# A change to a kernel

A Trainium2 kernel in raw Bass. Each change is traced through the code before it is run; then its result is given, and at the end why.

## The inputs

From the reference program:

~~~python
D_MODEL = 1024
BATCH = 1
SEQ = 512
DEPTH = 2
GRID_W = 64
CTX_LEN = 256
N_MIXERS = 2
N_FNET_LAYERS = (DEPTH + 1) // 2
N_RWKV_LAYERS = DEPTH // 2
N_VRES_LAYERS = N_RWKV_LAYERS - 1
FNET_GROUPS = 4
FNET_GROUP_DIM = D_MODEL // FNET_GROUPS
HEAD_SIZE = 64
N_HEADS = D_MODEL // HEAD_SIZE
D_DECAY_LORA = 64
D_AAA_LORA = 64
D_MV_LORA = 32
D_GATE_LORA = 128
N_DIRS = 2
N_EXPERTS = 16
D_EXPERT = 1024
CAPACITY_FACTOR = 2
NORM_EPS = 1e-6
LNX_EPS = 64e-5
HEAD_DIM = 64
N_GROUP_HEADS = 4
GROUP_WIDTH = N_GROUP_HEADS * HEAD_DIM
MIX_WIDTH = 4 * GROUP_WIDTH
MLA_Q_RANK = 256
MLA_KV_RANK = 128
MLA_NOPE = 64
MLA_ROPE = 32
MLA_V = 64
SWA_KV_HEADS = 2
SWA_WINDOW = 128
IDX_HEADS = 8
IDX_DIM = 32
DSA_TOPK = 256
FOX_HEADS = 4
D_FF = 4 * D_MODEL
ROPE_THETA = 10000.0
Q_BLOCK = 128
EPS = 1e-6
IN_WIDTH = sum(IN_SPLITS)
_drawn_inputs = setup_inputs
def setup_inputs(seed=0):
    out = dict(first_inputs(seed))
    for name, value in second_inputs(seed + 1).items():
        if name != "x":
            out[name + "_2"] = value
    return out
def setup_inputs(seed=0):
    import zlib
    import numpy as np
    out = dict(_drawn_inputs(seed))
    spreads = {}
    factors = {'ada_b': 3.033,
     'fnet_bo': 7.535,
     'rw_w1': 3.38,
     'rw_w2': 3.361,
     'rw_lnx_b': 8.0,
     'mla_q_norm_2': 8.0,
     'mla_kv_norm_2': 5.794,
     'swa_sinks_2': 8.0,
     'fox_b_f_2': 3.88}
    for name, (base, spread) in spreads.items():
        noise = np.random.default_rng([zlib.crc32(name.encode()), seed]).standard_normal(out[name].shape)
        drawn = base * np.exp(spread * noise) if base else spread * noise
        out[name] = __import__('jax').numpy.asarray(drawn.astype(out[name].dtype))
    for name, factor in factors.items():
        out[name] = (out[name] * factor).astype(out[name].dtype)
    return out
~~~

## The kernel

This version passes the check below. Parts that the changes do not touch are left out, as marked.

~~~python
import concourse.bass as bass
from concourse import mybir
from contextlib import ExitStack, contextmanager
import itertools
import math
import numpy as np
D = 1024
KT = D // 128
NX, NC = 512, 256
NE = 16
CAPX, CAPC = 2 * NX // NE, 2 * NC // NE
FILL = CAPX + CAPC
HALF = 512
RING = 3
ADA_SLABS, FNET_SLABS, EXPERT_SLABS, RWKV_SLABS, LAYER_SLABS = 12, 3, 6, 9, 24
# ... lines 16 to 20 left out
HEADS = 4
# ... lines 22 to 26 left out
_n = 0
# ... lines 28 to 33 left out
_n = 0
# ... lines 35 to 42 left out
_n = 0
# ... lines 44 to 48 left out
FN = {}
_n = 0
for _name, _w in [("C", 2 * 129), ("S", 2 * 128), ("cx", 2 * 257), ("cc", 129), ("sx", 2 * 255), ("sc", 127), ("alt", 386), ("w128", 1024)]:
    FN[_name] = (_n, _n + _w)
# ... lines 53 to 163 left out
AT_BANK, AT_FREE = {}, {}
# ... lines 165 to 180 left out
        self.order, self.last = order, 0
    def next(self, *name):
        at = place_in(self.order, name)
        n, self.last = at - self.last, at
        assert n > 0, name
        return n
    def one(self, *name):
        n = self.next(*name)
        assert n == 1, name
        return n
    def rest(self):
        n, self.last = len(self.order) - self.last, 0
# ... lines 193 to 197 left out
    def at(self, more=0):
# ... lines 199 to 211 left out
}
XS_BANK = {"xs0": 2, "xs1": 3, "xsc0": 0, "xsc1": 1}
# ... lines 214 to 222 stand in the diff
    True: {
        "g0x": (4, "dve", "ys0", 1), "g0c": (5, "dve", "ys0", 1), "u0x": (2, "dve", "sc1", 1), "u0c": (3, "dve", "sc1", 1),
# ... lines 225 to 244 left out
class Side:
# ... lines 246 to 250 left out
        self.first = False
    def add(self, name):
        self.t[name].n += 1
        return 1
# ... lines 255 to 270 left out
    def slot(self):
        name = self.source()
        return self.t[name].n % RING + (RING if name == "more" else 0)
    def landed(self):
        turn = self.t[self.source()]
        v = 16 * (turn.n // RING + 1)
        for i, per in turn.loops:
            v = i * (16 * per // RING) + v
        return v
    def next_slab(self):
        at = self.slot()
        self.t[self.source()].n += 1
        return (self.K.first_ring if self.first else self.K.ring)[at]
    @contextmanager
    def loop(self, name, turns):
        first = {k: t.n for k, t in self.t.items()}
# ... lines 287 to 297 left out
def build(nc, slabs_d, vecs_d, tabs1_d, tabs2_d, aux_d, lora_d, x_d, ctx_d, out_d, kv_d):
# ... lines 299 to 303 left out
    with stack:
        def sb(name, shape):
            return stack.enter_context(nc.sbuf_tensor(name, shape, f32))
        def sem(name):
            return stack.enter_context(nc.semaphore(name))
        ring = [sb(f"ring{s}", [128, KT, HALF]) for s in range(RING)]
        resx, resc = sb("resx", [128, KT, NX]), sb("resc", [128, KT, NC])
        hx, hc = sb("hx", [128, KT, NX]), sb("hc", [128, KT, NC])
        vecs, tabs1 = sb("vecs_sb", [128, NVEC]), sb("tabs1_sb", [128, NTAB1])
        mod = sb("mod", [128, 2, 6, KT, 2])
# ... lines 314 to 316 left out
        work = sb("work", [128, WORK])
        PB = stack.enter_context(nc.psum_tensor("bank", [128, 8, 512], f32))
        P = [PB[:, i, :] for i in range(8)]
        slab_loaded = [sem(f"slab_loaded{s}") for s in range(2 * RING)]
# ... lines 321 to 324 left out
        norm_dve, norm_act, norm_pe, norm_pool = (sem(n) for n in ("norm_dve", "norm_act", "norm_pe", "norm_pool"))
# ... lines 326 to 333 left out
        ad_pe, ad_dve, ad_act, x_loaded, context_loaded, waves_loaded = (sem(n) for n in ("ad_pe", "ad_dve", "ad_act", "x_loaded", "context_loaded", "waves_loaded"))
        rt_pe, rt_dve, rt_act, places_loaded = (sem(n) for n in ("rt_pe", "rt_dve", "rt_act", "places_loaded"))
        xs_filled, xs_drained, xs_drained_act = (sem(n) for n in ("xs_filled", "xs_drained", "xs_drained_act"))
        slab_used, filled, drained, fed, mix_used = (sem(n) for n in ("slab_used", "filled", "drained", "fed", "mix_used"))
        asked, answered, tables_loaded, aux_loaded, stored = (sem(n) for n in ("asked", "answered", "tables_loaded", "aux_loaded", "stored"))
# ... lines 339 to 341 left out
        def vec(name):
            return vecs[:, VEC[name][0]:VEC[name][1]]
# ... lines 344 to 353 left out
        def flat(t):
            return t[:, :, :].rearrange("p a b -> p (a b)")
        ident, ones, headones = tab("ident"), tab("ones"), tab("headones")
# ... lines 357 to 361 left out
        rwp = vec("rwp").rearrange("p (q j) -> p q j", q=KT + 1)
        router = vec("router").rearrange("p (l k e) -> p l k e", l=2, k=KT)
        layer2 = vec("layer2").rearrange("p (l j) -> p l j", l=2)
        segx = (resx, hx, NX, 0)
        segc = (resc, hc, NC, 1)
        sqx, sqc = cut(work, 0, KT, NX), cut(work, KT * NX, KT, NC)
        rstd = cut(work, KT * (NX + NC), NX + NC)
# ... lines 369 to 376 stand in the diff
        AO, o = cut(work, o, 3, 4 * 128), o + 12 * 128
# ... lines 378 to 381 left out
        w128, o = cut(work, o, D), o + D
        assert o <= 16384
        ux, uc = cut(work, 16384, KT, NX), cut(work, 16384 + KT * NX, KT, NC)
        wsum = [cut(work, 16384 + 4096 * q, 8, HALF) for q in range(2)]
        o = 16384 + 8192
        nyq, o = cut(work, o, KT, 2), o + 2 * KT
        ghalf, o = cut(work, o, KT, 2), o + 2 * KT
        ngate, o = cut(work, o, KT, 2), o + 2 * KT
# ... lines 390 to 399 left out
        slot, o = cut(work, o, 768), o + 768
# ... lines 401 to 412 left out
        index = stack.enter_context(nc.sbuf_tensor("index", [128, 2], mybir.dt.uint32))
# ... lines 414 to 418 left out
        token_places = flat(pickx)
        best, best_place = slot[0:48, 0:CAPX], slot[0:48, CAPX:2 * CAPX]
        places_x, gates_x, places_c, gates_c = (slot[:, 2 * CAPX + NE // 2 * q:2 * CAPX + NE // 2 * (q + 1)] for q in range(4))
        before = KT * (NX + NC) + NX + NC
        wide_router, before = cut(work, before, 2, KT, 32), before + 2 * KT * 32
        logit_shift, before = cut(work, before, 6, NE), before + 6 * NE
        less_shift, before = work[0:NE, before:before + 2], before + 2
        token_root, before = cut(work, before, 6), before + 6
        assert before <= 8192
        expert_strips = expert_rows
        sums_d = kv_d[1, 0:KT].rearrange("q p t -> (q p t)").rearrange("(n d) -> n d", d=D)
        all_rows_d = kv_d[:, :].rearrange("l q p t -> (l q p t)").rearrange("(n d) -> n d", d=D)
        sum_rows = htok[:, 2:6, :]
        assert o - 2 * D <= WORK - RING * KT * HALF
        xsTc = cut(left, 0, KT, 2 * CAPC)
        gactc, hidc = cut(expert_rows, 0, 2, HALF // 2), expert_rows[:, HALF:HALF + HALF // 2]
        hidTc, o = cut(work, o, KT, 2 * CAPC), o + KT * 2 * CAPC
        putc, o = cut(work, o, NC), o + NC
        ysc, o = cut(work, o, 2, HALF // 2), o + HALF
# ... lines 438 to 442 left out
        K.ring = ring + [cut(work, WORK - (RING - q) * KT * HALF, KT, HALF) for q in range(RING)]
# ... lines 444 to 529 left out
        S, o = cut(work, o, HEADS, NX), o + HEADS * NX
# ... lines 531 to 567 left out
        spread, o = cut(tabs1, o, 256), o + 256
# ... lines 569 to 604 left out
        def ex_count(order, l, i, name, first=0):
# ... lines 606 to 616 left out
        def rt_done(engine, name):
            order, count = {"pe": (RT_PE, rt_pe), "dve": (RT_DVE, rt_dve), "act": (RT_ACT, rt_act)}[engine]
            return count, place_in(order, (name,))
# ... lines 620 to 650 left out
        def level_banks(kind, g):
            b = {"H": (0, 4), "HT": (2, 6), "last": (2, 0)}[kind][g]
# ... lines 653 to 656 left out
        FIRST_PRE = (P[6], P[7]), (P[4], P[5])
        lv_dve, lv_act, lv_pool = (sem(n) for n in ("lv_dve", "lv_act", "lv_pool"))
# ... lines 659 to 669 stand in the diff
                at = n % (2 * RING)
                sp.dma_start(K.ring[at].rearrange("p a b -> p (a b)") if at >= RING else flat(ring[at]), slabs_d[first]).then_inc(slab_loaded[at], 16)
            def load_first(n, first):
                at = (n - ADA_SLABS - FNET_SLABS) % (2 * RING)
                sp.dma_start(K.first_ring[at].rearrange("p a b -> p (a b)") if at > RING else flat(K.first_ring[at]), slabs_d[first]).then_inc(slab_loaded[at], 16)
            def single(first, last, apart):
                for n in range(first, last):
                    sp.wait_ge(slab_used, n + 1 - apart)
                    load(n + RING)
            def experts(l, first, apart):
                others = {1: ("act", "g0"), 3: ("dve", "hid0"), 5: ("act", "g1"), 7: ("dve", "hid1"), 10: ("dve", "ys0"), 11: ("dve", "ys1")}
                def pair(i, last=False):
                    by_pe = 0
                    for q in range(12):
# ... lines 684 to 689 left out
                        else:
                            by_pe += 1
                            sp.wait_ge(slab_used, i * 6 + (first - apart + by_pe))
# ... lines 693 to 697 left out
                pair(NE // 2 - 1, True)
            for n in range(RING):
                load(n)
            e0 = ADA_SLABS + FNET_SLABS + LATE_SLABS
            m0 = e0 + NE * EXPERT_SLABS
            r0 = m0 + LATEST_SLABS
            e1 = r0 + RWKV_SLABS
# ... lines 705 to 724 stand in the diff
            sp.wait_ge(*rt_done("dve", "rows"))
            sp.dma_start(token_places, tabs1_d[:, TAB1["places"][0]:TAB1["places"][1]]).then_inc(places_loaded, 16)
            for n in range(f0, e0):
                sp.wait_ge(slab_used, n + 1)
                if n == f0 + RING:
                    sp.wait_ge(gathered, 32)
                load_first(n + 2 * RING, n + 2 * RING)
# ... lines 732 to 760 left out
            sp.wait_ge(slab_used, r0 + 7 - 48)
# ... lines 762 to 771 left out
        def _(pe):
# ... lines 773 to 793 left out
            def kept_warm(b, n, width=512):
                for _ in range(n):
                    pe.matmul(b[:, 0:width], ident, tabs1[:, 0:width], start=True, stop=True)
# ... lines 797 to 807 left out
            def dense(segs, first=None, again=None):
                pe.wait_ge(slab_loaded[me.slot()], me.landed())
# ... lines 810 to 820 left out
                pe.drain().then_inc(slab_used, 1)
# ... lines 822 to 827 left out
            ad = Steps(AD_PE)
            pe.wait_ge(tables_loaded, 32)
            def ada_slab(n):
                pe.wait_ge(slab_loaded[me.slot()], me.landed())
                w = me.next_slab()
                q = n % 4
                for k in range(KT):
                    for g in range(4):
                        m = mm(P[7][32 * g:32 * g + 32, 128 * q:128 * q + 128], cs[:, k, :], w[:, k, 128 * g:128 * g + 128], k, KT)
                if q == 3:
                    m.then_inc(ad_pe, ad.one("summed", n // 4))
                pe.drain().then_inc(slab_used, 1)
            def ada_turned(g):
                pe.wait_ge(*ad_done("act", "copied", g))
                if g:
                    pe.wait_ge(*ad_done("dve", "mod", g - 1))
                for q in range(4):
                    m = pe.transpose(P[6][:, 128 * q:128 * q + 128], adarow[:, (4 * g + q) * 128:(4 * g + q + 1) * 128], ident)
                m.then_inc(ad_pe, ad.one("turned", g))
            def late_slab(n):
                pe.wait_ge(slab_loaded[me.slot()], me.landed())
                w = me.next_slab()
                bank, q = (P[4], n) if n < 4 else (P[5], n - 4) if n < 6 else (P[2], n - 6) if n < 10 else (P[4], n - 10)
# ... lines 851 to 855 left out
                pe.drain().then_inc(slab_used, 1)
# ... lines 857 to 867 left out
            m.then_inc(ad_pe, ad.one("sums"))
# ... lines 869 to 871 left out
            pe.wait_ge(fed, me.next("fed"))
# ... lines 873 to 885 stand in the diff
                        pe.wait_ge(drained, me.reused())
                    b = me.next_bank()
                    name, wide_ = ("S", 128) if part is AO else ("C", 129)
                    for q in range(2):
                        for k in range(2):
                            kt = 4 * pair + 2 * q + k
                            if i == 0:
                                shifted(kt)
                            if i == 4:
# ... lines 895 to 911 stand in the diff
                mm(b[0:n, 0:257], of(AN)[0:2, :], fn("alt")[0:2, 0:257], 0, 3)
# ... lines 913 to 916 left out
            for g in range(4):
                for part in range(2):
# ... lines 919 to 923 left out
                    else:
                        mm(b[:, 0:255], AO[:, 0, 128 * g:128 * g + 128], fn("sx", 0, 255), 0, 2)
                        mm(b[:, 0:255], AO[0:127, 1, 128 * g:128 * g + 128], fn("sx", 1, 255)[0:127, :], 1, 2)
# ... lines 927 to 942 stand in the diff
            def raw_logits(tiles):
                pe.wait_ge(norm_dve, me.t["nd"].at(max(tiles) + 1))
                for h, b, n, j in ((resx, P[4], NX, 0), (resc, P[5], NC, 1)):
                    for k in tiles:
                        s = 32 * (k % 4)
# ... lines 948 to 963 stand in the diff
                    b = me.next_bank()
                    n = 386 if part == 0 else 382
# ... lines 966 to 972 stand in the diff
            added_squares(1, [(sqx, P[6], NX), (sqc, P[7], NC)])
            raw_logits(range(4, KT)).then_inc(rt_pe, rt.one("raw"))
# ... lines 975 to 977 left out
            def first_routing():
# ... lines 979 to 994 left out
                m.then_inc(rt_pe, rt.one("root"))
                pe.wait_ge(*rt_done("dve", "rows"))
                for tt in range(6):
                    m = mm(P[5][:, tt * NE:(tt + 1) * NE], expert_strips[:, tt * 128:(tt + 1) * 128], tab("strips"), 0, 1)
                m.then_inc(rt_pe, rt.one("logits"))
                for j in range(4, 6):
                    token_rows(j)
                pe.wait_ge(*rt_done("dve", "soft"))
# ... lines 1003 to 1009 left out
                m.then_inc(rt_pe, rt.one("gates"))
# ... lines 1011 to 1015 left out
                pe.wait_ge(*rt_done("dve", "best"))
                def spread(b, at, rows, count, table, places):
# ... lines 1018 to 1022 left out
                spread(P[7], 0, of_x, CAPX, best_place, x_places)
                spread(P[7], 32, of_c, CAPC, best_place, c_places).then_inc(rt_pe, rt.one("index"))
                spread(P[6], 8, of_x, CAPX, best, x_places)
# ... lines 1026 to 1032 stand in the diff
                else:
                    second_routing()
# ... lines 1035 to 1073 left out
            def first_experts_or_second(l, ctx):
                me.doubled = True
                def slab():
                    pe.wait_ge(slab_loaded[me.slot()], me.landed())
# ... lines 1078 to 1090 left out
                def experts(i, by_dma=False):
                    def bank(name):
                        b, engine, step, before = EX_BANK["last" if ctx and not by_dma and name[0] == "s" else ctx][name]
# ... lines 1094 to 1180 left out
                    for half in range(2):
# ... lines 1182 to 1194 left out
                        if ctx:
                            ba, bb = bank(f"sc{half}a"), bank(f"sc{half}b")
                            for c in range(2):
                                for q, b in ((0, ba), (1, bb)):
                                    rows = slice(64 * q, 64 * q + 64)
# ... lines 1200 to 1256 left out
            def banks(p, *name, after=()):
# ... lines 1258 to 1260 left out
                for engine in ("dve", "act", "pool"):
                    order = {"dve": RK_DVE, "act": RK_ACT, "pool": RK_POOL}[engine]
                    last = max(((-step[1], place_in(order, step[2:])) for step in list(after) + freed if step[0] == engine), default=None)
# ... lines 1264 to 1529 left out
            with me.loop("layer", 2) as l:
# ... lines 1531 to 1746 left out
                for c in range(2):
# ... lines 1748 to 1754 left out
                    for j in range(4):
                        pe.wait_ge(slab_loaded[me.slot()], me.landed())
# ... lines 1757 to 1766 left out
        def _(act):
            me = Side(act, K)
            t = me.t
            def tile_square(k, segs, wait=True):
                if wait:
                    act.wait_ge(norm_dve, me.next("nd"))
                for res, sq in segs:
                    m = act.activation(sq[:, k, :], res[:, k, :], ACT.Square)
                m.then_inc(norm_act, me.add("na"))
            def tile_squares(segs, wait=True):
                for k in range(KT):
                    tile_square(k, segs, wait)
# ... lines 1779 to 1792 left out
            both = [(resx, sqx), (resc, sqc)]
            act.wait_ge(tables_loaded, 32)
            act.wait_ge(fed, 1)
            act.activation(cs[:, :, 0:2], vec("c").rearrange("p (k j) -> p k j", j=2), ACT.Silu)
            act.drain().then_inc(answered, me.add("answered"))
            act.preload_act_table_set("natural_log_exp_and_others")
            ad = Steps(AD_ACT)
            def ada_copied(g):
                act.wait_ge(*ad_done("pe", "summed", g))
                act.activation(adarow[:, 512 * g:512 * g + 512], P[7][:, :], ACT.Copy).then_inc(ad_act, ad.one("copied", g))
            act.wait_ge(x_loaded, 16)
            for k in range(4):
                for half in range(2):
                    tile_square(k + 4 * half, [(resx, sqx0)], wait=False)
            act.wait_ge(*ad_done("pe", "sums"))
            for at, b, n in ((0, P[4], NX), (NX, P[5], NC)):
                act.activation(rstd[:, at:at + n], b[:, 0:n], ACT.Ln, bias=tiny, scale=1.0 / D)
            act.drain()
            act.activation(rstd[:, :], rstd[:, :], ACT.Exp, scale=-0.5).then_inc(norm_act, me.add("na"))
            ada_copied(0)
            act.wait_ge(*ad_done("dve", "mod", 0))
            for k in range(KT):
                act.activation(hx[:, k, 0:256], hx[:, k, 0:256], ACT.Identity, bias=mod[:, 0, 0, k, 0:1], scale=ghalf[:, k, 0:1])
                act.activation(hx[:, k, 257:512], hx[:, k, 257:512], ACT.Copy, scale=ghalf[:, k, 0:1]).then_inc(norm_act, me.add("na"))
            me.t["nd"].n += KT
            ada_copied(1)
            act.wait_ge(asked, me.next("asked"))
            for k in range(KT):
# ... lines 1821 to 1828 stand in the diff
                act.activation(late[first // LATE_SLABS][:, first % LATE_SLABS:first % LATE_SLABS + n, :].rearrange("p a b -> p (a b)"), bank[:, 0:128 * n], ACT.Copy).then_inc(late_copied, 1)
            def first_routing():
                rt = Steps(RT_ACT)
                act.wait_ge(*rt_done("pe", "root"))
                act.activation(token_root, P[6][:, 0:6 * NE].rearrange("p (t e) -> p t e", e=NE)[:, :, 0], ACT.Copy)
                act.drain().then_inc(rt_act, rt.one("root"))
                def token_rows(j):
                    tt, half = divmod(j, 2)
                    act.wait_ge(tok_filled, j + 1)
                    act.activation(htok[:, tt, 512 * half:512 * half + 512], P[j % 4][:, :], ACT.Copy, scale=token_root[:, tt:tt + 1]).then_inc(tok_drained, 1)
                for j in range(3):
                    token_rows(j)
                act.wait_ge(*rt_done("dve", "less"))
                act.activation(aff, aff, ACT.Exp).then_inc(rt_act, rt.one("exp"))
# ... lines 1843 to 1858 left out
            def second_routing():
                l, tiles = 1, 4
                act.wait_ge(asked, me.next("asked"))
# ... lines 1862 to 1864 left out
                for j in range(2 * tiles):
                    tt, half = divmod(j, 2)
                    act.wait_ge(tok_filled, 12 * l + j + 1)
                    act.activation(htok[:, tt, 512 * half:512 * half + 512], P[1 + j % 4][:, :], ACT.Copy).then_inc(tok_drained, 1)
# ... lines 1869 to 1933 left out
            def copied(p, dst, src, *name, scale=1.0):
# ... lines 1935 to 1949 left out
            def key_factors(p, d):
                pair = p + 1 if d == 0 else p
# ... lines 1952 to 2114 left out
            with me.loop("layer", 2) as l:
# ... lines 2116 to 2120 left out
                def copied(dst, src, *name, scale=1.0):
# ... lines 2122 to 2221 left out
            for k in range(KT):
                act.wait_ge(norm_dve, me.next("nd"))
                act.dma_start(out_d[128 * k:128 * k + 128, :], hx[:, k, :]).then_inc(stored, 16)
            act.wait_ge(stored, 16 * KT)
        @block.vector
        def _(v):
# ... lines 2228 to 2231 left out
            def tt(out, a, b, op):
                v.tensor_tensor(out, a, b, op)
# ... lines 2234 to 2240 left out
            def bc(x, *shape):
                return x.to_broadcast(list(shape))
# ... lines 2243 to 2258 left out
            ad = Steps(AD_DVE)
            v.wait_ge(context_loaded, 16)
            tt(sqc0, resc[:, :, :], resc[:, :, :], ALU.mult)
            v.drain()
            v.tensor_tensor(sqc0[:, 0:4, :], sqc0[:, 0:4, :], sqc0[:, 4:8, :], ALU.add).then_inc(ad_dve, ad.one("context"))
            for k in range(4):
                v.wait_ge(norm_act, 2 * k + 2)
                v.tensor_tensor(sqx0[:, k, :], sqx0[:, k, :], sqx0[:, k + 4, :], ALU.add).then_inc(ad_dve, ad.one("added", k))
# ... lines 2267 to 2278 stand in the diff
                tt(mods[:, 16 * g:16 * g + 16, :], P[6][:, :].rearrange("p (q r) -> p q r", r=32)[:, :, 0:2],
                   bc(vec("ada_b")[:, 16 * g:16 * g + 16].unsqueeze(2), 128, 16, 2), ALU.add)
                v.drain()
            def gained(j):
                m = mod[:, 0, 3 * j + 1, :, :]
                return v.scalar_tensor_tensor(m, m, 1.0, bc(norm_g[:, 0, j, :].unsqueeze(2), 128, KT, 2), ALU.add, ALU.mult)
            modulation(0)
            gained(0)
# ... lines 2287 to 2293 stand in the diff
            tt(nyq, nyq, mod[:, 0, 0, :, :], ALU.add)
            for k in range(KT):
                v.tensor_scalar(hc[:, k, 0:128], hc[:, k, 0:128], ghalf[:, k, 1:2], mod[:, 0, 0, k, 1:2], ALU.mult, ALU.add)
                v.tensor_scalar(hc[:, k, 129:256], hc[:, k, 129:256], ghalf[:, k, 1:2], None, ALU.mult).then_inc(norm_dve, me.add("nd"))
            me.first_bank()
            me.width = 6
            for pair in range(2):
                for _, _, n, part, j in FN_TILES:
                    v.wait_ge(filled, me.next("filled"))
                    b = me.next_bank()
                    w = 256 if part is AO else 258
# ... lines 2305 to 2314 stand in the diff
            for g in range(4):
                for dst, n in ((FE, 386), (FO, 382)):
                    v.wait_ge(filled, me.next("filled"))
                    b = me.next_bank()
                    v.tensor_copy(dst[:, g, :], b[:, 0:n]).then_inc(drained, 1)
# ... lines 2320 to 2333 stand in the diff
            for f in range(KT):
                if f == 4:
                    v.wait_ge(*rt_done("pe", "spread"))
# ... lines 2337 to 2342 stand in the diff
                    for res, n, j, at in ((resx, NX, 0, 0), (resc, NC, 1, (257, 255)[part])):
                        half = n // 2
                        first, last = res[:, f, part:half + 1 - part], res[:, f, n - 1:half:-1]
                        near = b[:, at:at + half + 1 - 2 * part]
                        far = near[:, 1:half] if part == 0 else near
                        v.scalar_tensor_tensor(first, near, mod[:, 0, 2, f, j:j + 1], first, ALU.mult, ALU.add)
# ... lines 2349 to 2353 left out
            def first_routing():
                me.t["na"].n += KT + 1
                v.wait_ge(norm_act, me.t["na"].at())
                v.wait_ge(*rt_done("pe", "raw"))
                v.tensor_tensor(expert_strips[:, 0:NX], P[4][:, :], rstd[:, 0:NX], ALU.mult)
                v.tensor_tensor(expert_strips[:, NX:768], P[5][:, 0:NC], rstd[:, NX:768], ALU.mult).then_inc(rt_dve, rt.one("rows"))
                v.memset(left[0:48, 0:NX], -1.0)
                v.wait_ge(*rt_done("pe", "logits"))
# ... lines 2362 to 2365 left out
                v.tensor_tensor(aff, aff, bc(amax.unsqueeze(2), 128, 6, NE), ALU.subtract).then_inc(rt_dve, rt.one("less"))
                v.wait_ge(*rt_done("act", "exp"))
# ... lines 2368 to 2371 left out
                v.tensor_tensor(aff, aff, bc(amax.unsqueeze(2), 128, 6, NE), ALU.mult).then_inc(rt_dve, rt.one("soft"))
                v.wait_ge(*rt_done("pe", "gates"))
# ... lines 2374 to 2376 left out
                for n in range(CAPX // 8):
                    rows = slice(0, 48 if n < CAPC // 8 else NE)
# ... lines 2379 to 2385 left out
                v.tensor_copy(best_place[32:48, 0:CAPC], best_index[32:48, 0:CAPC]).then_inc(rt_dve, rt.one("best"))
                v.wait_ge(*rt_done("pe", "index"))
                v.tensor_copy(index_x[:, :], P[7][:, 0:8])
                v.tensor_scalar(index_c[:, :], P[7][0:2 * CAPC, 32:40], float(NX), None, ALU.add).then_inc(rt_dve, rt.one("index"))
# ... lines 2390 to 2394 left out
                v.tensor_copy(index_kept[:, :], P[6][0:CAPX, 16:16 + NE]).then_inc(rt_dve, rt.one("tables"))
# ... lines 2396 to 2509 left out
                            v.scalar_tensor_tensor(resx[:, f, :], P[EX_BANK["last" if ctx else False][f"sx{f}"][0]][:, :], mod[:, l, 5, f, 0:1], resx[:, f, :], ALU.mult, ALU.add).then_inc(ex_drained, 1)
# ... lines 2511 to 2603 left out
                v.tensor_tensor(by_halves(XT, g), level_banks("last", g),
                                bc(eye2.unsqueeze(1).unsqueeze(1), 128, 2, 3, CH), ALU.add).then_inc(lv_dve, 1)
# ... lines 2606 to 2678 left out
                v.tensor_tensor(Bc[d][:, cs_, :], p3, bc(ETd[d][:, cs_].unsqueeze(2), 128, GC, CH), ALU.mult).then_inc(rk_dve, rk.one("bc", d, b))
# ... lines 2680 to 2817 left out
            with me.loop("layer", 2) as l:
# ... lines 2819 to 2979 left out
                v.tensor_tensor(h_t["t4"], h_t["t2"], hx[:, 4:8, 0:256], ALU.subtract).then_inc(ff_turned, 1)
# ... lines 2981 to 3000 left out
                for c in range(2):
# ... lines 3002 to 3014 left out
                    for j in range(4):
                        near, far = slice(0, 256), slice(256, 512)
                        combined(12 * c + 8 + j, lambda: plus(resx[:, 2 * j, near], c11, resx[:, 2 * j, near]))
                        for k, half, part in ((2 * j, far, c12), (2 * j + 1, near, c21), (2 * j + 1, far, c22)):
                            m = plus(resx[:, k, half], part, resx[:, k, half])
                            if c and half == far:
# ... lines 3021 to 3023 left out
            scaled([(resx, hx, NX, 0)], rstd2, lambda k, j: vec("final2")[:, k:k + 1])
        @block.gpsimd
# ... lines 3026 to 3040 stand in the diff
                pool.wait_ge(slab_loaded[me.slot()], me.landed())
                w = me.next_slab()
# ... lines 3043 to 3051 stand in the diff
                        pool.drain()
# ... lines 3053 to 3059 left out
            def rows_in(i):
# ... lines 3061 to 3064 left out
                pool.indirect_dma_start(rowsx, None, rows_d, bass.IndirectOffsetOnAxis(index[:, 0:1], 0)).then_inc(gathered, 16)
                pool.indirect_dma_start(rowsc, None, rows_d, bass.IndirectOffsetOnAxis(index[0:2 * CAPC, 1:2], 0)).then_inc(gathered, 16)
            pool.wait_ge(*rt_done("dve", "index"))
# ... lines 3068 to 3071 left out
            pool.wait_ge(*rt_done("dve", "tables"))
            with pool.Fori(0, NE // 2 - 1) as i:
# ... lines 3074 to 3080 left out
                for e in range(2):
                    rows = slice(CAPX * e, CAPX * e + CAPX)
# ... lines 3083 to 3087 left out
            def late_biases(first, n, j):
                rows, m = mods[:, first:first + n, :], mod[:, 1, 3 * j + 1, :, :]
# ... lines 3090 to 3144 left out
            for p in range(KT):
                for d in range(2):
                    before = p - 1 if d == 0 else p
# ... lines 3148 to 3157 left out
            with me.loop("layer", 2) as l:
                me.t["slab"].n += 8
                def sums(a, s1, s2, s3, s4):
                    pool.tensor_tensor(s3, a["a11"], a["a21"], ALU.subtract).then_inc(ff_pool, 1)
                    pool.tensor_tensor(s1, a["a21"], a["a22"], ALU.add).then_inc(ff_pool, 1)
                    pool.drain()
                    pool.tensor_tensor(s2, s1, a["a11"], ALU.subtract).then_inc(ff_pool, 1)
                    pool.drain()
                    pool.tensor_tensor(s4, a["a12"], s2, ALU.subtract).then_inc(ff_pool, 1)
                def half_sums(a, half):
# ... lines 3168 to 3171 left out
                    a11, a12, a21, a22 = (a[name][:, cut_, :] for name in ("a11", "a12", "a21", "a22"))
# ... lines 3173 to 3214 left out
def shape_tables():
# ... lines 3216 to 3240 left out
        half = d // 2
# ... lines 3242 to 3259 left out
    first = np.zeros((128, 4096))
    def put(name, a, w):
        lo = FN[name][0]
        for j, at in enumerate(range(0, a.shape[0], 128)):
# ... lines 3264 to 3269 left out
    for name, T, at in (("x", 512, 0), ("c", 256, 257)):
        half = T // 2
# ... lines 3272 to 3277 left out
def lay_out(i):
# ... lines 3279 to 3283 left out
    def add(w):
        nonlocal n
        k, cols = w.shape
        for c in range(0, cols, 512):
            part = w[:, c:c + 512]
            slabs[n].reshape(128, 8, 512)[:, 0:k // 128, 0:part.shape[1]] = part.reshape(k // 128, 128, -1).transpose(1, 0, 2)
            n += 1
    def moe(l):
        nonlocal n
        for e in range(0, NE, 2):
# ... lines 3294 to 3302 left out
                halves("moe_wu", h)
            first = n
# ... lines 3305 to 3319 stand in the diff
    add(np.concatenate([g["rw_w1"][0, 0], g["rw_w1"][0, 1], g["rw_a1"][0, 1], g["rw_a1"][0, 0], g["rw_g1"][0]], 1))
    for w in ("rw_wk", "rw_wv", "rw_wr"):
# ... lines 3322 to 3359 left out
    def rows(v):
# ... lines 3361 to 3389 left out
~~~

## The check

Each version is built for the chip and then run in the instruction-level simulator with its race detector on. The run must end, and the outputs must be finite and agree with the reference within bounds. A version can fail by a data race, a semaphore race, a deadlock, NaN or inf, wrong values, a read of memory that it has not written, or a refusal by the build. The simulator fills memory that was never written with NaN and refuses most reads of bytes that still belong to an earlier tile.

## Change 1, to the kernel above

~~~diff
--- before.py
+++ after.py
@@ -214,9 +214,9 @@
 AD_PE = [("sums",)] + [(_n, _g) for _g in range(3) for _n in ("summed", "turned")]
 AD_DVE = [("context",)] + [("added", _k) for _k in range(4)] + [("folded",)] + [("mod", _g) for _g in range(3)]
 AD_ACT = [("copied", _g) for _g in range(3)]
-FRONT = ["a0", "a1", "a2", "a3", "a4", "a5", "w0", "w1", "a6", "a7", "a8", "a9", "tables", "a10", "a11"]
+FRONT = ["a0", "a1", "a2", "a3", "w0", "w1", "a4", "a5", "a6", "a7", "a8", "a9", "a10", "a11", "tables"]
 RT_PE = [(_n,) for _n in ("shift", "spread", "raw", "root", "logits", "gates", "index", "tables")]
-RT_DVE = [(_n,) for _n in ("shift", "router", "spread", "rows", "less", "soft", "best", "index", "tables")]
+RT_DVE = [(_n,) for _n in ("shift", "spread", "router", "rows", "less", "soft", "best", "index", "tables")]
 RT_ACT = [(_n,) for _n in ("root", "exp")]
 EX_ACT = ["g0", "g1", "T0", "T1"]
 EX_BANK = {
@@ -369,8 +369,8 @@
         sqx0, sqc0 = cut(work, 8192, KT, NX), cut(work, 8192 + KT * NX, KT, NC)
         sqx3 = cut(work, 8192, KT, NX)
         gate_bias = cut(work, WORK - 2 * KT, KT, 2)
-        waves = work[:, 0:FN["S"][1]]
-        adarow = work[:, 1024:1024 + ADA_SLABS * 128]
+        tables = work[:, 0:KT * HALF]
+        adarow = work[:, KT * HALF:KT * HALF + ADA_SLABS * 128]
         cs = cut(work, WORK - 2 * KT - KT * 32, KT, 32)
         o = 8192
         AE, o = cut(work, o, 3, 4 * 129), o + 12 * 129
@@ -659,11 +659,13 @@
         block = stack.enter_context(nc.Block())
         @block.sync
         def _(sp):
+            sp.dma_start(resx[:, :, :], x_d.rearrange("(k p) t -> p k t", p=128)).then_inc(x_loaded, 16)
             sp.dma_start(vecs[:, :], vecs_d).then_inc(tables_loaded, 16)
+            sp.dma_start(resc[:, :, :], ctx_d.rearrange("(k p) t -> p k t", p=128)).then_inc(context_loaded, 16)
             sp.dma_start(tabs1[:, :], tabs1_d[:, 0:NTAB1]).then_inc(tables_loaded, 16)
-            sp.dma_start(resx[:, :, :], x_d.rearrange("(k p) t -> p k t", p=128)).then_inc(x_loaded, 16)
-            sp.dma_start(resc[:, :, :], ctx_d.rearrange("(k p) t -> p k t", p=128)).then_inc(context_loaded, 16)
-            sp.dma_start(waves, slabs_d[FRONT.index("tables")][:, 0:FN["S"][1]]).then_inc(waves_loaded, 16)
+            def load_tables(first, last):
+                sp.dma_start(tables[:, first:last], slabs_d[FRONT.index("tables")][:, first:last]).then_inc(waves_loaded, 16)
+            load_tables(0, FN["S"][1])
             def load(n, first=None):
                 sp.dma_start(flat(ring[n % RING]), slabs_d[n] if first is None else slabs_d[first]).then_inc(slab_loaded[n % RING], 16)
             def load_six(n, first):
@@ -705,20 +707,27 @@
             l0 = e1 + NE * EXPERT_SLABS
             f0 = ADA_SLABS + FNET_SLABS
             used = 0
-            for n in range(f0 - RING):
-                if FRONT[n] in ("w0", "w1"):
-                    sp.wait_ge(norm_pool, 2 + int(FRONT[n][1]))
+            for n in range(RING, f0):
+                before = FRONT[n - RING]
+                if before in ("w0", "w1"):
+                    sp.wait_ge(norm_pool, 1 + int(before[1]))
                 else:
                     used += 1
                     sp.wait_ge(slab_used, used)
-                load(n + RING)
+                if FRONT[n] == "tables":
+                    sp.dma_start(ring[n % RING][:, 0, 0:4], slabs_d[n][:, 0:4]).then_inc(slab_loaded[n % RING], 16)
+                else:
+                    load(n)
+                if FRONT[n] == "a3":
+                    load_tables(FN["S"][1], FN["w128"][1])
             sp.wait_ge(*rt_done("pe", "shift"))
             load_first(f0 + RING, f0 + RING)
-            sp.wait_ge(norm_pool, 4)
-            for n in range(f0 - RING, f0):
+            for n in range(f0, f0 + RING - 1):
                 used += 1
                 sp.wait_ge(slab_used, used)
-                load(n + RING)
+                load(n)
+            sp.wait_ge(slab_loaded[RING - 1], 16 * (f0 // RING))
+            load(f0 + RING - 1)
             sp.wait_ge(*rt_done("pe", "raw"))
             load_first(f0 + RING + 1, f0 + RING + 1)
             load_first(f0 + RING + 2, f0 + RING + 2)
@@ -873,13 +882,13 @@
             for n in range(4):
                 ada_slab(n)
             ada_turned(0)
+            kept_warm(P[0], 4)
             me.first_bank()
             me.width = 6
             pe.wait_ge(waves_loaded, 16)
             def fn(name, a=None, n=None):
                 lo, hi = FN[name]
-                whole = waves if name in "CS" else tables
-                return whole[:, lo:hi] if a is None else whole[:, lo + a * n:lo + (a + 1) * n]
+                return tables[:, lo:hi] if a is None else tables[:, lo + a * n:lo + (a + 1) * n]
             for pair in range(2):
                 for i, (src, at, n, part, _) in enumerate(FN_TILES):
                     if me.reuses():
@@ -895,17 +904,8 @@
                                 scaled(kt)
                             m = mm(b[0:n, wide_ * q:wide_ * (q + 1)], src[:, kt, at:at + n], fn(name, k, wide_), k, 2)
                     m.then_inc(filled, me.add("filled"))
-                for n in (4, 5) if pair == 0 else ():
-                    ada_slab(n)
-            me.t["slab"].n += 2
-            ada_slab(6)
-            ada_slab(7)
             pe.wait_ge(fed, me.next("fed"))
-            ada_turned(1)
-            ada_slab(8)
-            ada_slab(9)
-            pe.wait_ge(slab_loaded[me.slot()], me.landed())
-            tables = flat(me.next_slab())
+            pe.wait_ge(waves_loaded, 32)
             pe.wait_ge(drained, me.first_bank())
             def even(b, of):
                 n = 128 if of(AE[:, 0, :]).free_size() == 128 else 4
@@ -927,16 +927,16 @@
                         mm(b[:, 255:382], AO[0:127, 2, 128 * g:128 * g + 128], fn("sc")[0:127, :], 0, 1).then_inc(filled, me.add("filled"))
             pe.wait_ge(drained, me.reused())
             even(me.next_bank(), lambda a: a.rearrange("p (g f) -> p g f", g=4)[:, :, 128])
-            pe.drain().then_inc(slab_used, 1)
-            ada_slab(10)
-            ada_slab(11)
+            me.t["slab"].n += 2
+            for n in range(4, 8):
+                ada_slab(n)
+            ada_turned(1)
             rt = Steps(RT_PE)
             pe.wait_ge(drained, me.t["filled"].at(-3))
             pe.wait_ge(*ad_done("dve", "mod", 1))
             for k in range(KT):
                 m = mm(P[5][0:NE, 0:2], router[:, 0, k, :], mod[:, 0, 3, k, :], k, KT)
             m.then_inc(rt_pe, rt.one("shift"))
-            ada_turned(2)
             pe.wait_ge(fed, me.next("fed"))
             pe.wait_ge(drained, me.first_bank())
             me.width = 4
@@ -948,16 +948,20 @@
                         m = pe.matmul(b[s:s + 32, 0:n], wide_router[:, j, k, :], h[:, k, :], start=(k < 4), stop=(k >= 4))
                 return m
             for f in range(KT):
+                if f < 4:
+                    ada_slab(8 + f)
+                if f == 5:
+                    ada_turned(2)
                 if f == 2:
                     pe.wait_ge(*rt_done("dve", "shift"))
                     for j in range(2):
                         m = mm(P[5][:, 16 + NE * j:16 + NE * j + NE], less_shift[:, j:j + 1].to_broadcast([NE, 128]), ident[0:NE, 0:NE], 0, 1)
                     m.then_inc(rt_pe, rt.one("spread"))
                 if f == 6:
-                    pe.wait_ge(*rt_done("dve", "spread"))
+                    pe.wait_ge(*rt_done("dve", "router"))
                     raw_logits(range(4))
                 if f % 4 == 0:
-                    pe.wait_ge(norm_pool, 4)
+                    pe.wait_ge(norm_pool, 3)
                 for part in range(2):
                     if me.reuses():
                         pe.wait_ge(drained, me.reused())
@@ -966,7 +970,8 @@
                     for g in range(4):
                         m = mm(b[:, 0:n], wsum[part][:, 4 * (f // 4) + g, 128 * (f % 4):128 * (f % 4) + 128], (FE, FO)[part][:, g, :], g, 5 - part)
                         if f == 4 and part == 1 and g == 0:
-                            m.then_inc(slab_used, 2)
+                            me.t["slab"].n += 1
+                            m.then_inc(slab_used, 3)
                     if part == 0:
                         m = mm(b[:, 0:n], w128[0:4, 128 * f:128 * f + 128], FM[0:4, :], 4, 5)
                     m.then_inc(filled, me.add("filled"))
@@ -1026,7 +1031,7 @@
                 spread(P[6], 40, of_c, CAPC, best, c_places)
                 mm(P[6][0:CAPX, 16:16 + NE], best_place[of_x, :], ident[of_x, of_x], 0, 1).then_inc(rt_pe, rt.one("tables"))
                 pe.wait_ge(tok_drained, 12)
-                kept_warm(P[1], 4)
+                kept_warm(P[1], 8)
             def moe(l, ctx):
                 if ctx:
                     first_routing()
@@ -1821,8 +1826,10 @@
                 act.activation(resx[:, k, :], resx[:, k, :], ACT.Identity, bias=gate_bias[:, k, 0:1])
                 act.activation(resc[:, k, :], resc[:, k, :], ACT.Identity, bias=gate_bias[:, k, 1:2])
             act.drain().then_inc(answered, me.add("answered"))
-            ada_copied(2)
-            tile_squares(both)
+            for k in range(KT):
+                if k == 3:
+                    ada_copied(2)
+                tile_square(k, both)
             root(rstd, [(P[6], NX), (P[7], NC)])
             def late_copy(bank, first, n, summed):
                 act.wait_ge(late_summed, summed)
@@ -2267,12 +2274,17 @@
             v.wait_ge(norm_act, KT + 1)
             tt(ux, resx[:, :, :], bc(rstd[:, 0:NX].unsqueeze(1), 128, KT, NX), ALU.mult)
             v.drain()
-            half = NX // 2
-            near, far = ux[:, :, 1:half], ux[:, :, NX - 1:half:-1]
-            tt(hx[:, :, 1:half], near, far, ALU.add)
-            tt(hx[:, :, half + 1:NX], near, far, ALU.subtract)
-            tt(hx[:, :, 0:1], ux[:, :, 0:1], ux[:, :, 0:1], ALU.add)
-            v.tensor_tensor(nyq[:, :, 0:1], ux[:, :, half:half + 1], ux[:, :, half:half + 1], ALU.add).then_inc(ad_dve, ad.one("folded"))
+            tt(uc, resc[:, :, :], bc(rstd[:, NX:NX + NC].unsqueeze(1), 128, KT, NC), ALU.mult)
+            for u, h, n, j in ((ux, hx, NX, 0), (uc, hc, NC, 1)):
+                if j:
+                    v.drain()
+                half = n // 2
+                near, far = u[:, :, 1:half], u[:, :, n - 1:half:-1]
+                tt(h[:, :, 1:half], near, far, ALU.add)
+                tt(h[:, :, half + 1:n], near, far, ALU.subtract)
+                tt(h[:, :, 0:1], u[:, :, 0:1], u[:, :, 0:1], ALU.add)
+                m = v.tensor_tensor(nyq[:, :, j:j + 1], u[:, :, half:half + 1], u[:, :, half:half + 1], ALU.add)
+            m.then_inc(ad_dve, ad.one("folded"))
             def modulation(g):
                 v.wait_ge(*ad_done("pe", "turned", g))
                 v.wait_ge(tables_loaded, 32)
@@ -2287,7 +2299,6 @@
             v.drain()
             v.tensor_scalar(ghalf, mod[:, 0, 1, :, :], 0.5, None, ALU.mult).then_inc(ad_dve, ad.one("mod", 0))
             v.drain()
-            v.wait_ge(norm_pool, 1)
             me.t["na"].n += 1 + 2 * KT
             tt(nyq, nyq, ghalf, ALU.mult)
             v.drain()
@@ -2305,10 +2316,6 @@
                     dst = part[0:n, w * pair:w * pair + w] if j is None else part[0:n, j, w * pair:w * pair + w]
                     v.tensor_copy(dst, b[0:n, 0:w]).then_inc(drained, 1)
             v.drain().then_inc(fed, me.add("fed"))
-            modulation(1)
-            tt(gate_bias, bc(vec("fnet_bo").unsqueeze(2), 128, KT, 2), mod[:, 0, 2, :, :], ALU.mult)
-            v.tensor_scalar(ngate, mod[:, 0, 2, :, :], -1.0, None, ALU.mult).then_inc(ad_dve, ad.one("mod", 1))
-            v.drain().then_inc(asked, me.add("asked"))
             rt = Steps(RT_DVE)
             v.memset(wide_router[:, :, :, :], 0.0)
             me.first_bank()
@@ -2320,14 +2327,12 @@
             v.wait_ge(filled, me.next("filled"))
             v.tensor_copy(FM[0:4, :], me.next_bank()[0:4, 0:386]).then_inc(drained, 1)
             v.drain().then_inc(fed, me.add("fed"))
+            modulation(1)
+            tt(gate_bias, bc(vec("fnet_bo").unsqueeze(2), 128, KT, 2), mod[:, 0, 2, :, :], ALU.mult)
+            v.tensor_scalar(ngate, mod[:, 0, 2, :, :], -1.0, None, ALU.mult).then_inc(ad_dve, ad.one("mod", 1))
+            v.drain().then_inc(asked, me.add("asked"))
             v.wait_ge(*rt_done("pe", "shift"))
             v.tensor_copy(less_shift, P[5][0:NE, 0:2]).then_inc(rt_dve, rt.one("shift"))
-            modulation(2)
-            gained(1).then_inc(ad_dve, ad.one("mod", 2))
-            v.drain()
-            for j in range(2):
-                m = v.tensor_tensor(wide_router[:, j, :, 0:NE], router[:, 0, :, :], bc(mod[:, 0, 4, :, j:j + 1], 128, KT, NE), ALU.mult)
-            m.then_inc(rt_dve, rt.one("router"))
             me.first_bank()
             me.width = 4
             v.wait_ge(answered, me.next("answered"))
@@ -2337,6 +2342,13 @@
                     for j, lo, hi in ((0, 0, 4), (1, 4, 6)):
                         m = v.tensor_copy(logit_shift[:, lo:hi, :], bc(P[5][:, 16 + NE * j:16 + NE * j + NE].unsqueeze(1), 128, hi - lo, NE))
                     m.then_inc(rt_dve, rt.one("spread"))
+                if f == 5:
+                    modulation(2)
+                    gained(1).then_inc(ad_dve, ad.one("mod", 2))
+                    v.drain()
+                    for j in range(2):
+                        m = v.tensor_tensor(wide_router[:, j, :, 0:NE], router[:, 0, :, :], bc(mod[:, 0, 4, :, j:j + 1], 128, KT, NE), ALU.mult)
+                    m.then_inc(rt_dve, rt.one("router"))
                 for part in range(2):
                     v.wait_ge(filled, me.next("filled"))
                     b = me.next_bank()
@@ -3026,15 +3038,6 @@
         def _(pool):
             me = Side(pool, K)
             pool.wait_ge(norm_act, KT + 1)
-            pool.tensor_tensor(uc, resc[:, :, :], rstd[:, NX:NX + NC].unsqueeze(1).to_broadcast([128, KT, NC]), ALU.mult)
-            pool.drain()
-            half = NC // 2
-            near, far = uc[:, :, 1:half], uc[:, :, NC - 1:half:-1]
-            pool.tensor_tensor(hc[:, :, 1:half], near, far, ALU.add)
-            pool.tensor_tensor(hc[:, :, half + 1:NC], near, far, ALU.subtract)
-            pool.tensor_tensor(hc[:, :, 0:1], uc[:, :, 0:1], uc[:, :, 0:1], ALU.add)
-            pool.tensor_tensor(nyq[:, :, 1:2], uc[:, :, half:half + 1], uc[:, :, half:half + 1], ALU.add).then_inc(norm_pool, 1)
-            pool.drain()
             pool.wait_ge(*ad_done("dve", "folded"))
             me.t["slab"].n = FRONT.index("w0")
             for half in range(2):
@@ -3043,9 +3046,8 @@
                 pool.tensor_tensor(wsum[0][:, 4 * half:4 * half + 4, :], w[:, 0:4, :], w[:, 4:8, :], ALU.add)
                 pool.tensor_tensor(wsum[1][:, 4 * half:4 * half + 4, :], w[:, 0:4, :], w[:, 4:8, :], ALU.subtract)
                 pool.drain().then_inc(norm_pool, 1)
-            me.t["slab"].n = FRONT.index("tables")
-            pool.wait_ge(slab_loaded[me.slot()], me.landed())
-            pool.tensor_copy(w128[0:4, :], flat(me.next_slab())[0:4, FN["w128"][0]:FN["w128"][1]]).then_inc(norm_pool, 1)
+            pool.wait_ge(waves_loaded, 32)
+            pool.tensor_copy(w128[0:4, :], tables[0:4, FN["w128"][0]:FN["w128"][1]]).then_inc(norm_pool, 1)
             def squares_summed(tiles, parts):
                 for k in tiles:
                     if k > 1:
@@ -3305,15 +3307,14 @@
             halves("moe_wd", 0)
             halves("moe_wd", 1)
             slabs[[first + 1, first + 2]] = slabs[[first + 2, first + 1]]
-    add(g["ada_w"][0][:, 0:6 * HALF])
+    add(g["ada_w"][0][:, 0:4 * HALF])
     wo = g["fnet_wo"][0].reshape(4, 256, D)
     far = np.concatenate([np.zeros((4, 1, D), f), wo[:, 255:128:-1]], 1)
     add(np.concatenate([wo[:, 0:128].reshape(512, D), far.reshape(512, D)], 0))
-    add(g["ada_w"][0][:, 6 * HALF:10 * HALF])
+    add(g["ada_w"][0][:, 4 * HALF:])
     slabs[n] = fnet
     slabs[n][0:4, FN["w128"][0]:FN["w128"][1]] = wo[:, 128]
     n += 1
-    add(g["ada_w"][0][:, 10 * HALF:])
     add(g["ada_w"][1][:, 0:LATE_SLABS * HALF])
     moe(0)
     add(g["ada_w"][1][:, LATE_SLABS * HALF:])
~~~

### Trace

1. Hunks in order.
- FRONT becomes a0–a3 (0–3), w0 4, w1 5, a4–a11 (6–13), tables 14. RT_DVE swaps "router" and "spread".
- `waves` and the ring-held table slab become `tables = work[:, 0:4096]`; `adarow` moves to work 4096:5632.
- SP: reordered input loads. `load_tables` puts two DMAs on `waves_loaded`. The ring loop is re-counted, with a four-column dummy load for slot 2.
- PE: `kept_warm(P[0], 4)`; slabs a4–a11 and `ada_turned(1)`, `ada_turned(2)` move; `waves_loaded` waited at 16 and at 32; norm_pool 4→3; slab_used 2→3; `kept_warm(P[1], 8)`.
- ACT: `ada_copied(2)` moves inside the square loop at k == 3.
- DVE: takes the context fold from Pool; `modulation(1)` and `modulation(2)` move later.
- Pool: loses the context fold and its increment; w128 comes from `tables`.
- Host: slab order follows FRONT.

2. Ring counts. `for n in range(RING, f0)` with f0 = 15: n = 3 waits used 1 (a0), n = 6 waits used 4 (a3). n = 7 follows w0 and waits norm_pool 1; n = 8 follows w1 and waits norm_pool 2. n = 9 waits used 5 (a4), and n = 14 waits used 10 (a9). Then n = 15 and 16 wait 11 and 12 (a10, a11). Slots are n % 3: w0 in 1, w1 in 2, a10 in 0, a11 in 1, tables in 2. PE consumes 0–3, adds 2, takes 6–9, then 10–13, then adds 1, reaching 15. The 3 added to slab_used stands for w0, w1 and tables, so the total is 15. The counts agree.

3. Dummy load. Slot 2 receives n = 2, 5, 8, 11, 14: five loads, 80. `sp.wait_ge(slab_loaded[RING - 1], 16 * (f0 // RING))` waits exactly 80 before `load(f0 + RING - 1)` overwrites the slot. Nobody reads the dummy, and that wait closes the overwrite.

4. Host order. Columns 0:4·HALF give a0–a3, then w0 and w1, then columns from 4·HALF (eight slabs, if that array is twelve wide as ADA_SLABS says), then `slabs[n] = fnet`. This matches FRONT.

5. Table offsets. FN gives C 0:258, S 258:514, cx to 1028, cc 1157, sx 1667, sc 1794, alt 2180, w128 3204. The first DMA covers 0:514 and the second 514:3204. All reads are written by one of these, in range of 4096.

6. Do the two DMAs share a semaphore safely? Both end in `.then_inc(waves_loaded, 16)`. The first is issued at the start. The second is issued after `load(n)` for "a3", whose preceding wait is `slab_used` ≥ 1. That increment comes from PE's `ada_slab(0)`, which waits on `slab_loaded` and stands behind PE's wait on `tables_loaded`, never on `waves_loaded`. SP does not wait for waves_loaded either. Hence the second may be in flight while the first is unfinished.

7. PE then does `pe.wait_ge(waves_loaded, 16)` before reading C and S. PE's earlier waits (a0–a3 landed, adarow copied, inputs) say nothing of the first waves DMA. The Trainium skill's DMA page states that completion is not FIFO per issuing engine, and that two in-flight DMAs sharing one semaphore can have early increments of the later one fill the earlier one's count. The later DMA's 16, or a mix of both, can meet the wait at 16 with C or S not landed. Before the change only one DMA incremented this semaphore. By contrast `tables_loaded` has two SP DMAs at the start and every printed wait on it is for 32, and step 3's line shows that SP queue order is not relied on. The wait at 16 is unprotected. The later waits at 32 (PE, Pool) need both DMAs and are sound.

8. adarow against squares. sqc starts at work 4096 with 256 columns per tile, so tiles 4 and 5 are 5120:5632. `ada_copied(2)` writes adarow 1024:1536, which is also work 5120:5632, before `tile_square(4)`. PE reads it in `ada_turned(2)` at f == 5, after the f == 4 matmuls. ACT's `tile_square(4)` waits only for the tile-4 norm_dve count, which DVE can give once f == 4 is filled; DVE's wait for "turned" 2 stands only at f == 5. The printed lines show nothing putting the tile-4 square after the transposes. The line holding the norm_dve increment is left out, but `raw_logits` counts one per tile. This is a second, later fault: a write over bytes that PE may still be reading.

9. adarow groups 0 and 1: work 4096:5120, sqc tiles 0–3. Their transposes precede the f loop on PE, and squares follow filled results of that loop, so they are ordered.

10. The moved fold. DVE reads rstd after `norm_act` KT + 1 and writes uc, then drains before the context turn and folds into hc and nyq before "folded". Pool waits "folded" before writing `wsum`, which shares ux/uc. The removed `norm_pool, 1` wait guarded hc and nyq, now written by DVE itself with drains following. Pool's three remaining increments match the waits 1, 2 and 3.

11. Deadlock check. `modulation(1)` waits for turned 1; PE reaches it after the last `even` and slabs a4–a7, which need no later DVE result. "summed" 2 comes at f = 3, copied at ACT k = 3 after tile 2, and turned at PE f = 5. DVE asks for it at its f = 5, with tile 4 done. "spread" at f = 4 precedes "router" at f = 5, as RT_DVE now lists them. No cycle appears.

12. Banks. P[7] is re-summed only after `ada_turned` has waited for "copied". P[6] is rewritten only after "mod" g − 1. `kept_warm(P[0], 4)` precedes the first bank use on the same engine.

13. Weighing: two unordered pairs exist. The `waves_loaded` wait at 16 is met earliest, on the first transform matmul, and is a wait that either of two in-flight DMAs' increments can meet. The adarow overwrite comes much later and would be a data race. The forecast is a semaphore race first.

Verdict before the run: it fails with a semaphore race (chance of passing: 14 in 100).

### Result

The version failed with a data race.

~~~text
RaceCondition: Single-core race (core 0)
WRITE(work) without proper synchronization with prior op READ(work) which is PE instruction #553, but this WRITE is only synchronized with PE instructions through #552.
Prior Instruction I-1237 :  PE Matmult wait:S[ad_dve]>=8 out=[dt.float32@bank_set+3072:[[4096, 128], [1, 128]]] in=[dt.float32@tabs1_sb_set:[[2338, 128], [1, 128]], dt.float32@work_set+5120:[[25344, 128], [1, 128]]] start_tensor_calc=True stop_tensor_calc=True is_transpose=True tile_size=(128, 128) tile_position=(0, 0) 
Current Instruction I-15567 : ACT Activation out=[dt.float32@work_set+5120:[[25344, 128], [1, 256]]] in=[dt.float32@resc_set+1024:[[2048, 128], [1, 256]], 0, 1, 0] func=ActivationFunctionType.Square  update:S[norm_act]++1
~~~

## Trying a fix

Step 8 found it: I-1237 is the first transpose of `ada_turned(2)`, reading `adarow` at work 5120; I-15567 is ACT's Square of `resc` at 1024, tile 4. ACT must wait for "turned" 2, which spares both moved calls and also covers tile 5.

~~~diff
--- before.py
+++ after.py
@@ -1830,4 +1830,6 @@
                 if k == 3:
                     ada_copied(2)
+                if k == 4:
+                    act.wait_ge(*ad_done("pe", "turned", 2))
                 tile_square(k, both)
             root(rstd, [(P[6], NX), (P[7], NC)])
~~~

"turned" 2 is counted by the fourth transpose, so the wait orders all four reads before tiles 4 and 5. No cycle shows: ACT copies group 2 at k == 3, and PE reaches f == 5 without needing tile 4's square. The run reported nothing at the `waves_loaded` wait of 16, and slab a0's full count stands before the second table load, so that pair stays as it is. A later hidden fault is the main risk. Chance of passing: 82 in 100.

The patched version passed the check.

The pass confirms that ACT's wait for "turned" 2 closes the reported pair and adds no deadlock; the patched version was not run on a chip. The patch cures the fault, since all four transposes now precede tile 4's squares. It gives up the overlap between those transposes and ACT's tile-4 squares, also the `sqx` one that touches no byte of `adarow`. Calling `ada_turned(2)` before the f == 4 matmuls would be another place; that was not run.

## Why change 1 failed

The deciding rule is that a cross-engine overwrite needs a semaphore path that starts after the read. The Trainium skill's architecture page calls unsynchronized access to the same memory a real hazard.

Before the change, `adarow` began at work 1024, so group 2 lay on `sqx` tile 4. `ada_turned(2)` stood ahead of the f loop on PE, and the tile squares waited through `norm_dve` for results of that loop, so its reads were already behind them. Group 2 lies under a tile 4 at both addresses, so the later call in the loop, not the new address alone, lost this order.

A run on the chip could give wrong modulation values; this was not tried.

The trace in hindsight. Step 8 found exactly the reported pair, but step 13 ranked it below the `waves_loaded` wait, which was not reported. The patched version keeps `pe.wait_ge(waves_loaded, 16)` and both table DMAs, and it passed.

Step 6 is false where it concludes that the second table DMA may be in flight while the first is unfinished, and step 7 where it says that PE's earlier waits tell nothing of the first, that the later DMA's increments can meet the wait at 16 too soon, and that this wait is unprotected. The first is issued before `load(0)`; both it and that load span 128 partitions, so all 16 DMA engines. The Trainium skill's DMA page says that each engine's semaphore increment lands only after every earlier write from that engine, across queues. So `slab_loaded` at 16 for a0 implies that the first table's data and increments landed. PE waits for it in `ada_slab(0)`, and only the resulting `slab_used` lets SP issue the second table load. The non-FIFO warning's example is a later DMA on fewer engines, and the shared-semaphore warning needs both DMAs in flight at once; neither case arises here. Step 13 is therefore false too where it counts two unordered pairs and speaks of two in-flight DMAs. Counting engines on the a0 load would have closed that suspicion and left step 8 as the forecast.

To carry over. When a scratch buffer moves or its reader moves later, compare its element range with each tile written there, and check that the waits before the writer reach past the read itself. Before calling a shared DMA semaphore racy, check whether the later DMA's increments are ordered after those that the wait counts, for example because an intervening 16-engine DMA's awaited increments already cover the earlier DMA.
